# Start-up order, background conditioning start, Fourier pacing and weight release in a two-layer DiT kernel

A Trainium2 kernel in Tile, reviewed for correctness before it was run.

## The reference

~~~python
import math
import jax, jax.numpy as jnp
from jax import lax
import numpy as np
D_MODEL = 1024
BATCH = 1
SEQ = 256
DEPTH = 2
GRID_W = 64
CTX_LEN = 256
HEAD_DIM = 64
A_HEADS = 8
A_KV_HEADS = 2
A_GROUP = A_HEADS // A_KV_HEADS
B_HEADS = 4
B_V_DIM = 2 * HEAD_DIM
C_GROUPS = 4
C_GROUP_DIM = 128
N_BRANCH = 3
BRANCH_W = 512
A_Q_W = A_HEADS * HEAD_DIM
A_KV_W = A_KV_HEADS * HEAD_DIM
B_QK_W = B_HEADS * 2 * HEAD_DIM
B_V_W = B_HEADS * B_V_DIM
C_W = C_GROUPS * C_GROUP_DIM
GATE_W = N_BRANCH * D_MODEL
IN_W = A_Q_W + 2 * A_KV_W + 2 * B_QK_W + B_V_W + C_W + GATE_W
D_FF = ((8 * D_MODEL // 3 + 127) // 128) * 128
N_MOD = 9
Q_BLOCK = 128
ROPE_THETA = 10000.0
EPS = 1e-6
kernel_name = "hybrid_gqa_diffattn_fourier_macaron_dit"
def rmsnorm(x, g):
    xf = x.astype(jnp.float32)
    y = xf * lax.rsqrt(jnp.mean(xf * xf, axis=-1, keepdims=True) + EPS)
    return (y * g.astype(jnp.float32)).astype(x.dtype)
def modulate(x, shift, scale):
    return x * (1 + scale[:, None, :]) + shift[:, None, :]
def swiglu(x, wi, wo):
    g, u = jnp.split(x @ wi, 2, axis=-1)
    return (jax.nn.silu(g) * u) @ wo
def ffn_half(h, m, k, g_norm, wi, wo):
    hn = modulate(rmsnorm(h, g_norm), m[3 * k], m[3 * k + 1])
    return h + 0.5 * m[3 * k + 2][:, None, :] * swiglu(hn, wi, wo)
def axial_rope(n_tok):
    rows = n_tok // GRID_W
    row = jnp.repeat(jnp.arange(rows, dtype=jnp.float32), GRID_W)
    col = jnp.tile(jnp.arange(GRID_W, dtype=jnp.float32), rows)
    n_freq = HEAD_DIM // 4
    inv = jnp.power(ROPE_THETA, -jnp.arange(n_freq, dtype=jnp.float32) / n_freq)
    ang = jnp.concatenate([row[:, None] * inv, col[:, None] * inv], axis=-1)
    return jnp.cos(ang), jnp.sin(ang)
def apply_rope(x, cos, sin):
    shp = (1, x.shape[1]) + (1,) * (x.ndim - 3) + (x.shape[-1] // 2,)
    cs = cos.reshape(shp).astype(x.dtype)
    sn = sin.reshape(shp).astype(x.dtype)
    x1, x2 = jnp.split(x, 2, axis=-1)
    return jnp.concatenate([x1 * cs - x2 * sn, x1 * sn + x2 * cs], axis=-1)
def split_projection(z):
    sizes = (A_Q_W, A_KV_W, A_KV_W, B_QK_W, B_QK_W, B_V_W, C_W)
    idx = []
    o = 0
    for s in sizes:
        o += s
        idx.append(o)
    return jnp.split(z, idx, axis=-1)
def project_tokens(hn, w_in, qk_g, cos, sin):
    bn, n = hn.shape[:2]
    qa, ka, va, qb, kb, vb, uc, gl = split_projection(hn @ w_in)
    qa = rmsnorm(qa.reshape(bn, n, A_KV_HEADS, A_GROUP, HEAD_DIM), qk_g[0])
    ka = rmsnorm(ka.reshape(bn, n, A_KV_HEADS, HEAD_DIM), qk_g[1])
    va = va.reshape(bn, n, A_KV_HEADS, HEAD_DIM)
    qb = rmsnorm(qb.reshape(bn, n, B_HEADS, 2, HEAD_DIM), qk_g[2])
    kb = rmsnorm(kb.reshape(bn, n, B_HEADS, 2, HEAD_DIM), qk_g[3])
    vb = vb.reshape(bn, n, B_HEADS, B_V_DIM)
    if cos is not None:
        qa = apply_rope(qa, cos, sin)
        ka = apply_rope(ka, cos, sin)
        qb = apply_rope(qb, cos, sin)
        kb = apply_rope(kb, cos, sin)
    uc = uc.reshape(bn, n, C_GROUPS, C_GROUP_DIM)
    return qa, ka, va, qb, kb, vb, uc, gl
def gqa_attend(q, k, v):
    s = jnp.einsum('bqhgd,bkhd->bhgqk', q.astype(jnp.float32) * HEAD_DIM ** -0.5, k.astype(jnp.float32))
    p = jax.nn.softmax(s, axis=-1)
    return jnp.einsum('bhgqk,bkhd->bqhgd', p.astype(v.dtype), v)
def diff_attend(q, k, v, lam):
    s = jnp.einsum('bqhmd,bkhmd->bhmqk', q.astype(jnp.float32) * HEAD_DIM ** -0.5, k.astype(jnp.float32))
    p = jax.nn.softmax(s, axis=-1)
    p = p[:, :, 0] - lam * p[:, :, 1]
    return jnp.einsum('bhqk,bkhe->bqhe', p.astype(v.dtype), v)
def sweep_query_blocks(fn, q):
    bn, s = q.shape[:2]
    nb = s // Q_BLOCK
    blocks = jnp.moveaxis(q.reshape((bn, nb, Q_BLOCK) + q.shape[2:]), 1, 0)
    out = jnp.moveaxis(lax.map(fn, blocks), 0, 1)
    return out.reshape((bn, s) + out.shape[3:])
def diff_lambda(lp, lam_init):
    lpf = lp.astype(jnp.float32)
    return jnp.exp(jnp.sum(lpf[0] * lpf[1])) - jnp.exp(jnp.sum(lpf[2] * lpf[3])) + lam_init
def fourier_mix(u):
    f = jnp.fft.fft2(u.astype(jnp.float32), axes=(1, 3), norm='ortho')
    return jnp.real(f).astype(u.dtype)
def merge_branches(ya, yb, yc, gl, w_branch, w_out):
    bn, n = ya.shape[:2]
    br = jnp.stack([ya.reshape(bn, n, BRANCH_W), yb.reshape(bn, n, BRANCH_W), yc.reshape(bn, n, BRANCH_W)], axis=2)
    proj = jnp.einsum('bnie,ied->bnid', br, w_branch)
    gates = jax.nn.sigmoid(gl.reshape(bn, n, N_BRANCH, D_MODEL))
    return jnp.sum(gates * proj, axis=2) @ w_out
def setup_inputs(seed: int = 0) -> dict:
    key = jax.random.key(seed)
    ks = jax.random.split(key, 16)
    f32 = jnp.float32
    d = D_MODEL
    x = jax.random.normal(ks[0], (BATCH, SEQ, d), f32)
    c = jax.random.normal(ks[1], (BATCH, d), f32)
    ctx = jax.random.normal(ks[2], (BATCH, CTX_LEN, d), f32)
    c_ctx = jax.random.normal(ks[3], (d,), f32)
    w_ada = jax.random.normal(ks[4], (DEPTH, d, N_MOD * d), f32) * (0.5 * d ** -0.5)
    b_ada = jax.random.normal(ks[5], (DEPTH, N_MOD * d), f32) * 0.02
    norm_g = 1.0 + 0.05 * jax.random.normal(ks[6], (DEPTH, 3, d), f32)
    ffn_wi = jax.random.normal(ks[7], (DEPTH, 2, d, 2 * D_FF), f32) * d ** -0.5
    ffn_wo = jax.random.normal(ks[8], (DEPTH, 2, D_FF, d), f32) * D_FF ** -0.5
    w_in = jax.random.normal(ks[9], (DEPTH, d, IN_W), f32) * d ** -0.5
    qk_g = 1.0 + 0.05 * jax.random.normal(ks[10], (DEPTH, 4, HEAD_DIM), f32)
    diff_lam = 0.1 * jax.random.normal(ks[11], (DEPTH, 4, HEAD_DIM), f32)
    diff_subln_g = 1.0 + 0.05 * jax.random.normal(ks[12], (DEPTH, B_V_DIM), f32)
    w_branch = jax.random.normal(ks[13], (DEPTH, N_BRANCH, BRANCH_W, d), f32) * BRANCH_W ** -0.5
    w_out = jax.random.normal(ks[14], (DEPTH, d, d), f32) * d ** -0.5
    return {"x": x, "c": c, "ctx": ctx, "c_ctx": c_ctx, "w_ada": w_ada, "b_ada": b_ada,
            "norm_g": norm_g, "ffn_wi": ffn_wi, "ffn_wo": ffn_wo, "w_in": w_in, "qk_g": qk_g,
            "diff_lam": diff_lam, "diff_subln_g": diff_subln_g, "w_branch": w_branch, "w_out": w_out}
def reference(x, c, ctx, c_ctx, w_ada, b_ada, norm_g, ffn_wi, ffn_wo, w_in, qk_g,
              diff_lam, diff_subln_g, w_branch, w_out):
    cos, sin = axial_rope(x.shape[1])
    h, hc = x, ctx
    for l in range(DEPTH):
        last = l == DEPTH - 1
        ml = jnp.split(jax.nn.silu(c) @ w_ada[l] + b_ada[l], N_MOD, axis=-1)
        mc = jnp.split(jax.nn.silu(c_ctx)[None] @ w_ada[l] + b_ada[l], N_MOD, axis=-1)
        h = ffn_half(h, ml, 0, norm_g[l, 0], ffn_wi[l, 0], ffn_wo[l, 0])
        hc = ffn_half(hc, mc, 0, norm_g[l, 0], ffn_wi[l, 0], ffn_wo[l, 0])
        hn = modulate(rmsnorm(h, norm_g[l, 1]), ml[3], ml[4])
        hcn = modulate(rmsnorm(hc, norm_g[l, 1]), mc[3], mc[4])
        qa, ka, va, qb, kb, vb, uc, gl = project_tokens(hn, w_in[l], qk_g[l], cos, sin)
        qa_c, ka_c, va_c, qb_c, kb_c, vb_c, uc_c, gl_c = project_tokens(hcn, w_in[l], qk_g[l], None, None)
        lam_init = 0.8 - 0.6 * math.exp(-0.3 * l)
        lam = diff_lambda(diff_lam[l], lam_init)
        ka_all = jnp.concatenate([ka_c, ka], axis=1)
        va_all = jnp.concatenate([va_c, va], axis=1)
        kb_all = jnp.concatenate([kb_c, kb], axis=1)
        vb_all = jnp.concatenate([vb_c, vb], axis=1)
        ya = sweep_query_blocks(lambda qblk: gqa_attend(qblk, ka_all, va_all), qa)
        yb = sweep_query_blocks(lambda qblk: diff_attend(qblk, kb_all, vb_all, lam), qb)
        yb = rmsnorm(yb, diff_subln_g[l]) * (1.0 - lam_init)
        yc = fourier_mix(uc)
        h = h + ml[5][:, None, :] * merge_branches(ya, yb, yc, gl, w_branch[l], w_out[l])
        if not last:
            ya_c = gqa_attend(qa_c, ka_c, va_c)
            yb_c = rmsnorm(diff_attend(qb_c, kb_c, vb_c, lam), diff_subln_g[l]) * (1.0 - lam_init)
            yc_c = fourier_mix(uc_c)
            hc = hc + mc[5][:, None, :] * merge_branches(ya_c, yb_c, yc_c, gl_c, w_branch[l], w_out[l])
        h = ffn_half(h, ml, 2, norm_g[l, 2], ffn_wi[l, 1], ffn_wo[l, 1])
        if not last:
            hc = ffn_half(hc, mc, 2, norm_g[l, 2], ffn_wi[l, 1], ffn_wo[l, 1])
    return h
_drawn_inputs = setup_inputs
def setup_inputs(seed=0):
    import zlib
    import numpy as np
    out = dict(_drawn_inputs(seed))
    spreads = {}
    factors = {'norm_g': 2.842, 'qk_g': 8.0, 'diff_lam': 4.433, 'diff_subln_g': 6.854}
    for name, (base, spread) in spreads.items():
        noise = np.random.default_rng([zlib.crc32(name.encode()), seed]).standard_normal(out[name].shape)
        drawn = base * np.exp(spread * noise) if base else spread * noise
        out[name] = __import__('jax').numpy.asarray(drawn.astype(out[name].dtype))
    for name, factor in factors.items():
        out[name] = (out[name] * factor).astype(out[name].dtype)
    return out
~~~

## The kernel before

This version passed the check below.

Parts that the change does not touch are left out, as marked.

~~~python
import math
from contextlib import ExitStack, nullcontext
import numpy as np
import concourse.bass as bass
import concourse.tile as tile
from concourse import mybir
from concourse.masks import make_identity
F32 = mybir.dt.float32
F32R = mybir.dt.float32r
BF16 = mybir.dt.bfloat16
I32 = mybir.dt.int32
AF = mybir.ActivationFunctionType
ALU = mybir.AluOpType
AX = mybir.AxisListType
P = 128
D = 1024
KT = 8
SEQ = 256
CTX = 256
NTOK = SEQ + CTX
DEPTH = 2
DFF = 2816
NF = DFF // P
NF0 = 6
HD = 64
GRID_W = 64
EPS = 1e-6
RSQRT_MAGIC = float(0x5F3759DF)
RSQRT_SCALE = 13.337216752394747
RSQRT_POLY = (8.9940373, -12.00455029, 10.80903658, -5.14650815)
NU = 6
NA = 2
NRAW = 3
NK = SEQ // 2 + 1
URG = 300
PACE = [dict(order="u0 p0 c0 p1 c1 p2 c2 p3 c3 a0 p4 a1 p5 a2 a3 b0 r0 b1 b2 b3", queues=2, post=12.0, tt=1.2, h1=2.0, sa=4.5, sb=4.4, tr=1.7, sq=1.1, col=6.0, f=2.7, norm=2.5, ncol=2.5, slack=0.0),
        dict(order="u0 p0 p1 c0 p2 c1 c2 p3 a0 c3 p4 g0 p5 g1 a1 a2 g2 a3 g3 b0 r0 b1 b2 b3", queues=2, post=12.0, tt=1.2, h1=2.0, sa=3.2, sb=4.0, tr=1.7, sq=0.8, col=6.5, f=1.5, norm=4.0, ncol=5.0, slack=0.4)]
def _r(ap):
    return ap.bitcast(F32)
# ... lines 40 to 71 left out
class Task:
    def __init__(self, after=(), gen=None):
        self.after, self.gen = list(after), gen
        self.ready, self.done = 0.0, False
class Interleave:
    def __init__(self, queues, slack):
# ... lines 78 to 89 left out
    def head(self, q):
        while q and q[0].done:
            q.pop(0)
        return q[0] if q and all(a.done for a in q[0].after) else None
    def step(self, task):
        try:
            r = next(task.gen)
        except StopIteration:
            task.done = True
            return True
        if r is None:
# ... lines 101 to 107 left out
    def pump(self):
        for q in self.queues:
            k = self.head(q)
            while k and k.ready <= self.t and self.step(k) and k.done:
                k = self.head(q)
    def flush(self, tasks):
        while not all(k.done for k in tasks):
            heads = sorted((k for k in map(self.head, self.queues) if k), key=lambda k: k.ready)
            for k in heads:
# ... lines 117 to 127 left out
class WeightStream:
    def __init__(self, nc, pool, pieces, nraw, nhi):
        self.nc = nc
        self.pieces = pieces
        self.raw = [pool.tile([P, 1024], F32, name=f"wraw{i}") for i in range(nraw)]
        self.hi = [pool.tile([P, 512], F32R, name=f"whi{i}") for i in range(nhi)]
        self.lo = [pool.tile([P, 512], F32R, name=f"wlo{i}") for i in range(nhi)]
# ... lines 135 to 155 left out
    def next(self, key):
# ... lines 157 to 161 left out
        return self._parts(i)[1:]
    def done(self, n=1):
        self.freed += n
        self.ahead()
class Net:
    def __init__(self, ctx, tc, io):
        self.tc, self.nc, self.io = tc, tc.nc, io
        pool = ctx.enter_context(tc.tile_pool(name="sb", bufs=1))
        psum = ctx.enter_context(tc.tile_pool(name="ps", bufs=1, space=bass.MemoryType.PSUM))
        dram = ctx.enter_context(tc.tile_pool(name="dr", bufs=1, space=bass.MemoryType.DRAM))
        self.pool = pool
        self.mm = Rot([psum.tile([P, 512], F32, name=f"mm{i}") for i in range(4)])
        self.att = Rot([psum.tile([P, 512], F32, name=f"att{i}") for i in range(4)])
        self.park = dram.tile([P, KT, NTOK], F32, name="park")
        pool.tile([P, 8], F32, name="gap0")
        self.hn = [pool.tile([P, KT, NTOK], F32R, name=f"hn{i}") for i in range(2)]
        pool.tile([P, 8], F32, name="gap1")
        self.gt = Rot([pool.tile([P, 512], F32, name=f"gt{i}") for i in range(2)])
        self.e1 = Rot([pool.tile([P, 512], F32, name=f"e1{i}") for i in range(2)])
        self.ft = Rot(self.gt.items + self.e1.items)
        self.pack = Rot([pool.tile([P, 512], F32R, name=f"pack{i}") for i in range(2)])
        self.ada = [pool.tile([P, 72, 2], F32, name=f"ada{l}") for l in range(DEPTH)]
        self.small = pool.tile([P, 210], F32, name="small")
# ... lines 185 to 188 left out
        self.ident = pool.tile([P, P], F32, name="ident")
        self.identr = pool.tile([P, P], F32R, name="identr")
        self.ones = pool.tile([P, P], F32, name="ones")
        self.acol = pool.tile([P, KT, 2], F32, name="acol")
        self.gcol = [pool.tile([P, KT, 2], F32, name=f"gcol{i}") for i in range(2)]
        self.ssum = [pool.tile([P, 256], F32, name=f"ssum{i}") for i in range(2)]
        self.sm = Rot([pool.tile([P, 24], F32, name=f"sm{i}") for i in range(10)])
        self.rope = pool.tile([P, 4, 2, 2, 64], F32, name="rope")
        self.gq = pool.tile([P, 4, 64], F32, name="gq")
        self.nlam = pool.tile([P, 1], F32, name="nlam")
        self.subc = pool.tile([P, 1], F32, name="subc")
# ... lines 200 to 203 left out
    def region(self, tag, dt, name):
        return self.pool.tile([P, 8, 512], dt, name=f"{tag}_{name}", tag=tag)
# ... lines 206 to 236 left out
    def mm3(self, out, lhs, rhs, first, last):
# ... lines 238 to 241 left out
        mm(out, ll, rh, start=False, stop=last)
    def cond_region(self, name, after=None):
        nc = self.nc
        t = self.region("ya", F32, name)
# ... lines 246 to 259 left out
    def bg_plan(self, n):
        self.bg_n, self.bg_done, self.bg_time = n, 0, 0
        self.bg_total = 512 * (2 * NF + 2 * (KT - 3) + KT)
    def during(self, w):
        self.bg_time += w
        while self.bg_done < self.bg_n and self.bg_done < math.ceil(self.bg_n * self.bg_time / self.bg_total):
# ... lines 266 to 291 left out
    def norm_scale(self, l, k, n, kt=slice(0, KT)):
        a, w = (3 * k + 1) * KT, kt.stop - kt.start
        self.nc.vector.scalar_tensor_tensor(
            self.acol[:, kt, :n], self.ada[l][:, a + kt.start:a + kt.stop, :n], 1.0,
            self.ng[:, l, k, kt].unsqueeze(2).to_broadcast([P, w, n]), op0=ALU.add, op1=ALU.mult)
    def gate_col(self, l, k, f, n):
        self.nc.vector.tensor_scalar(self.gcol[k % 2][:, :, :n], self.ada[l][:, (3 * k + 2) * KT:(3 * k + 3) * KT, :n], f,
                                     None, op0=ALU.mult)
    def norm_apply(self, l, k, kt, half, r):
        nc = self.nc
        c = _half(half)
        t = self.ft.next()[:, :256]
        nc.vector.scalar_tensor_tensor(t, self.h[:, kt, c], self.acol[:, kt, half:half + 1], r, op0=ALU.mult, op1=ALU.mult)
        b = self.ada[l][:, 3 * k * KT + kt, half:half + 1]
        hi, lo = self.hn[0][:, kt, c], self.hn[1][:, kt, c]
# ... lines 307 to 317 left out
    def raw_apply(self, kt):
        nc = self.nc
        hi, lo = (x[:, kt, 2:258] for x in self.raw_hn)
        h, a = self.h[:, kt, 0:256], self.acol[:, kt, 0:1]
        nc.scalar.activation(hi, h, AF.Copy, scale=a)
        nc.vector.scalar_tensor_tensor(lo, h, a, _r(hi), op0=ALU.mult, op1=ALU.subtract)
# ... lines 324 to 330 left out
    def norm_steps(self, l, k, half):
        yield 0.0, 0.0, self.pace["norm"]
        dg = self.ft.next()[:, :256]
        with self.urgent():
            self.col_scale(self.ssum[half], D, dg)
        yield 0.2, 1.2, self.pace["ncol"]
        r = self.spread_cols(dg)
        for kt in range(KT):
# ... lines 339 to 347 left out
    def ffn(self, l, j, halves, near, after):
        nc, W = self.nc, self.stream
        N = 256 * len(halves)
# ... lines 351 to 358 left out
        def gu(f, parts):
            pg, pu = self.mm.next(), self.mm.next()
            ws = {}
            for i, (a, b) in enumerate(parts):
                for x, ps in enumerate((pg, pu)):
                    for kt in range(KT):
                        if i == 0 and kt % 4 == 0:
                            ws[x, kt // 4] = W.next(("wi", l, j, f, x))
                        wh, wl = ws[x, kt // 4]
                        s = slice(kt % 4 * P, kt % 4 * P + P)
                        if f < early:
                            rhs = [x[:, kt, :] for x in self.raw_hn]
                            self.mm3(ps[:, 0:258], (wh[:, s], wl[:, s]), rhs, kt == 0, kt == KT - 1)
                        else:
                            self.mm3(ps[:, a:b], (wh[:, s], wl[:, s]), self.hn_rhs(kt, a, b), kt == 0, kt == KT - 1)
                        if i == len(parts) - 1 and kt % 4 == 3:
                            W.done()
                            self.during(N // 2)
            silu_mul(f, pg, pu)
        def silu_mul(f, pg, pu):
            t = self.ft.next()[:, :N]
            hi, lo = hid_slot(f)
            if f < early:
                r, c, gs = self.ssum[1], self.sm.next(), self.ft.next()
                g0, u0 = gs[:, 0:N], gs[:, N:2 * N]
                nc.vector.tensor_copy(c[:, 0:1], pg[:, 0:1])
                nc.vector.tensor_copy(c[:, 1:2], pu[:, 0:1])
                nc.vector.tensor_tensor(g0, pg[:, 2:258], r, op=ALU.mult)
                nc.vector.tensor_tensor(u0, pu[:, 2:258], r, op=ALU.mult)
                nc.scalar.activation(g0, g0, AF.Identity, bias=c[:, 0:1])
                nc.scalar.activation(t, g0, AF.Tanh, scale=0.5)
                nc.vector.scalar_tensor_tensor(t, t, 1.0, g0, op0=ALU.add, op1=ALU.mult)
                nc.vector.scalar_tensor_tensor(t, u0, c[:, 1:2], t, op0=ALU.add, op1=ALU.mult)
                self.split(hi, lo, t)
                return
            nc.scalar.activation(t, pg[:, :N], AF.Tanh, scale=0.5)
            nc.vector.scalar_tensor_tensor(t, t, 1.0, pg[:, :N], op0=ALU.add, op1=ALU.mult)
            nc.vector.tensor_tensor(t, t, pu[:, :N], op=ALU.mult)
            self.split(hi, lo, t)
        def first_pair():
            ps = [[self.mm.next() for _ in range(2)] for _ in range(2)]
            for h in range(2):
                for f in range(2):
                    for x in range(2):
                        for i in range(2):
                            wh, wl = W.next(("wi", l, j, f, x, h))
                            for y in range(2):
                                kt = 4 * h + 2 * i + y
                                s = slice(y * P, y * P + P)
                                self.mm3(ps[f][x], (wh[:, s], wl[:, s]), self.hn_rhs(kt, 0, N), kt == 0, kt == KT - 1)
                            W.done()
                        self.during(N // 2)
                    if h == 1:
                        silu_mul(f, *ps[f])
        def part(ps, ws, key, free, fs, a, b, first, last):
            n = len(fs) // 2
            for i, f in enumerate(fs):
                if len(ws) == i // n:
                    ws.append(W.next(key))
                wh, wl = ws[i // n]
                s = slice(i % n * P, i % n * P + P)
                hi, lo = hid_slot(f)
                self.mm3(ps[:, a:b], (wh[:, s], wl[:, s]), (hi[:, a:b], lo[:, a:b]),
                         first and i == 0, last and i == len(fs) - 1)
                if free and i % n == n - 1:
                    W.done()
        F0, F1, F2 = range(NF0), range(NF0, NF0 + 8), range(NF0 + 8, NF)
        def wo(m, groups):
            po = self.mm.next()
            for i, (x, fs) in enumerate(groups):
                part(po, [], ("wo", l, j, m, x), True, fs, 0, N, i == 0, i == len(groups) - 1)
                self.during(N)
            for half in halves:
                self.update(m, half, po, g)
        for f in range(NF):
            if l == j == 0 and f < 2:
                if f == 0:
                    first_pair()
            else:
                gu(f, [(0, 256), (256, 512)] if f < 2 and N == 512 else [(0, N)])
            if f == 0 and early:
                for kt in range(KT):
                    self.norm_apply(l, 2, kt, 0, self.ssum[1])
            if f == 1:
                near()
            if f == NF0 + 2:
                self.gate_col(l, k, 0.25, len(halves))
                fin, self.fin = self.fin, lambda m, half: None
                for m in range(KT):
                    wo(m, ((0, F0),))
                self.fin = fin
        rest = ((1, F1), (2, F2))
        if j == 0:
            pre = lambda: self.norm_scale(l, 1, 2)
        elif l + 1 < DEPTH:
            pre = lambda: self.norm_scale(l + 1, 0, 2)
        if len(halves) == 1:
            for m in range(KT):
                wo(m, rest)
            after(0)
            return
# ... lines 460 to 516 left out
    def unit_proj(self, l, u, kv_only, run, first, needs, post):
        W = self.stream
        c0 = [0, 0]
        if kv_only:
            c0[1] = 256 if u < NA else 128
        banks = [[self.mm.next() for _ in range(2)] for _ in range(2)]
        ws = [None] * KT
        for kts in [(k,) for k in range(KT - 3)] + [range(KT - 3, KT)]:
            for half in range(2):
                if half == 1:
                    yield first
                for kt in kts:
                    if half == 0:
                        ws[kt] = W.next(("win", l, u, kt // 2))
                    wh, wl = ws[kt]
                    s = slice(c0[half], 384)
                    for tt in range(2):
                        c = self.tok(half, tt)
                        self.mm3(banks[half][tt][:, s], (self.hn[0][:, kt, c], self.hn[1][:, kt, c]),
                                 (wh[:, s], wl[:, s]), kt == 0, kt == KT - 1)
                    if half == 1:
                        W.done()
                    yield 6 * (384 - c0[half]) / 2400, 0.5 * half
        yield needs
        run.start(post, self.unit_post(u, banks, c0))
    def unit_post(self, u, ps, c0s):
        nc = self.nc
# ... lines 544 to 572 left out
        kd = 4 if is_a else 2
        cost, lat = 7.0, self.pace["post"]
        for half in range(2):
            c0, a0, n, v, a = c0s[half], a0s[half], ns[half], vv[half], aa[half]
            nc.vector.tensor_tensor(v, v, yy[half], op=ALU.mult)
            kinds = ((0, 0, 4), (1, 4, 5)) if is_a else ((2, 0, 2), (3, 2, 4))
# ... lines 579 to 591 left out
            for tt in range(2):
                c = slice(tt * P, tt * P + P)
                pq, pk = self.pack.next(), self.pack.next()
                cols = []
                if c0 == 0:
                    if is_a:
                        t = pq.rearrange("p (a x d) -> p a x d", a=4, d=HD)
# ... lines 599 to 611 left out
                yield 0.0, cost, lat
                cost, lat = 0.5, self.pace["tt"]
                pe = len(cols) * 0.11
                while cols:
# ... lines 616 to 621 left out
                yield pe, 0.0, 0.3
            cost, lat = 0.004 * 2 * ns[1] * HD, self.pace["h1"]
    def scores(self, half, st, q, kd, kl, e, qts):
        nc = self.nc
# ... lines 626 to 650 left out
    def att_a(self, j, half, pr, e):
# ... lines 652 to 656 left out
        for x, qts in enumerate(((0,), (1,)) if half == 0 else ((0, 1),)):
            for p, rc in self.scores(half, st, 2 * pr + e, 4, 5, slots[x], qts):
                nc.vector.tensor_scalar(p, p, rc, None, op0=ALU.mult)
                es.append(p)
        yield 0.43 * w, 1.1 * w, self.pace["sa"]
        pt, = yield from self.PT.get(1)
        self.spread(half, es, pt)
        self.ep.put(slots)
        yield 0.43 * w, 0.6 * w, self.pace["tr"]
        dg = yield from self.dg.get(1)
        o = self.att.next()[:, 0:256]
# ... lines 668 to 682 left out
    def att_b(self, b, half):
# ... lines 684 to 688 left out
        for qts in ((0,), (1,)) if half == 0 else ((0, 1),):
# ... lines 690 to 697 left out
            self.ep.put(slots[1:])
            yield 0.85, 2.4, self.pace["sb"]
        pt, = yield from self.PT.get(1)
        self.spread(half, es, pt)
        self.ep.put(held)
        yield 0.43 * w, 0.6 * w, self.pace["tr"]
        slots = yield from self.ep.get(1)
        o = self.att.next()[:, 0:256]
# ... lines 706 to 713 left out
        nc.vector.tensor_scalar(t, o, self.subc, None, op0=ALU.mult)
        yield 0.107 * 3 * nk, 0.5, self.pace["sq"]
        dg = yield from self.dg.get(1)
        self.col_scale(sq, P, dg[0])
        yield 0.2, 1.2, self.pace["col"]
        r = self.spread_cols(dg[0])
        self.dg.put(dg)
        nc.vector.tensor_tensor(t, t, r, op=ALU.mult)
        self.split(self.yb[:, b, c], self.yb[:, 4 + b, c], t)
        self.ep.put(slots)
        yield 0.45, 0.7, 0.0
    def load_tables(self):
        w = 2 * NK
        self.tabs = [self.mg[:, x, :w] for x in range(2)] + [self.mg[:, 2, 0:256]]
        for x in range(2):
            self.nc.gpsimd.dma_start(self.tabs[x], self.io["dftn"][:, x, :])
        self.nc.gpsimd.dma_start(self.tabs[2], self.io["dftc"])
    def split_tables(self):
        w = 2 * NK
        for x, t in enumerate(self.tabs):
            hi, lo = (self.pt[:, x, :w], self.pt[:, 2 + x, :w]) if x < 2 else (self.pt[:, 4, :256], self.pt[:, 4, 256:])
            self.tc.keep_in_program_order(self.nc.scalar.copy(hi, t))
            self.nc.vector.tensor_tensor(lo, t, _r(hi), op=ALU.subtract)
    def uc_proj(self, l, halves, hn1):
        W = self.stream
        banks = [[self.mm.next() for _ in range(2)] for _ in halves]
        ws = [None] * KT
        for kts in (range(KT - 2), (KT - 2,), (KT - 1,)):
            for half in range(2):
                if half == 1 and kts[0] == 0 and 1 in halves:
                    yield hn1
                if half == 0 and kts[0] == KT - 2:
                    self.split_tables()
                for kt in kts:
                    if half == 0:
                        ws[kt] = W.next(("uc", l, kt // 2))
                    if half in halves:
                        for tt in range(2):
                            c = self.tok(half, tt)
                            self.mm3(banks[half][tt], (self.hn[0][:, kt, c], self.hn[1][:, kt, c]), ws[kt], kt == 0, kt == KT - 1)
                    if half == 1:
                        W.done()
                    yield 1.28 * (half in halves), 0.6 * half
        for half in halves:
            for tt in range(2):
                t = 2 * half + tt
                self.split(self.u1[:, t, :], self.u1[:, 4 + t, :], banks[half][tt])
    def fourier(self, g, half, s):
        nc = self.nc
        ps = self.att.next()[:, 0:2 * NK]
        gc = slice(g * P, g * P + P)
        for tt in range(2):
            t = 2 * half + tt
            self.mm3(ps, (self.u1[:, t, gc], self.u1[:, 4 + t, gc]), (self.pt[:, tt, 0:2 * NK], self.pt[:, 2 + tt, 0:2 * NK]),
                     tt == 0, tt == 1)
        parts = self.ya[:, s, :], self.ya[:, s + 1, :]
        hi, lo = (x[:, 0:2 * NK] for x in parts)
        self.split(hi, lo, ps)
        pos, neg = slice(NK + 1, 2 * NK), slice(2 * NK, 3 * NK - 1)
        nc.scalar.mul(parts[0][:, neg], _r(hi[:, pos]), -1.0)
        nc.vector.tensor_scalar(parts[1][:, neg], _r(lo[:, pos]), -1.0, None, op0=ALU.mult)
        yield 0.64, 0.5, self.pace["f"]
        po = self.att.next()[:, 0:256]
        cos = [bass.AP(x.tensor, x.offset, [x.ap[0], [1, 2], [1, P]]) for x in parts]
        sin = [x[:, NK:3 * NK].rearrange("p (a b) -> p a b", a=2)[:, :, 0:P] for x in parts]
        for x, rhs in enumerate((cos, sin)):
            self.mm3(po, (self.pt[:, 4, x * P:x * P + P], self.pt[:, 4, 256 + x * P:256 + x * P + P]), rhs, x == 0, x == 1)
        c = _half(half)
        self.split(self.yb[:, g, c], self.yb[:, 4 + g, c], po)
        yield 0.64, 0.4, 0.0
    def gemm8(self, ps, key, rhs):
        W = self.stream
        for kt in range(KT):
            if kt % 4 == 0:
                wh, wl = W.next(key)
            s = slice(kt % 4 * P, kt % 4 * P + P)
            self.mm3(ps, (wh[:, s], wl[:, s]), rhs(kt), kt == 0, kt == KT - 1)
            if kt % 4 == 3:
                W.done()
            if kt % 2 == 1:
                yield 6 * ps.shape[-1] / 2400, 0.6 * (kt % 4 == 3)
    def branch(self, l, i, y, mp, N, first, last, needs):
        nc, W = self.nc, self.stream
        early = i == 1 and "g" in PACE[l]["order"]
        pgs = []
        for x in range(0 if early else 2):
            pgs.append(self.mm.next()[:, :N])
            yield from self.gemm8(pgs[x], ("gate", l, i, 2 * mp + x), lambda kt: self.hn_rhs(kt, 0, N))
        yield needs
        for x in range(2):
            m = 2 * mp + x
            pp = self.mm.next()[:, :N]
            wh, wl = W.next(("wbr", l, i, mp))
            for kt in range(4):
                s = slice(kt * P, kt * P + P)
                self.mm3(pp, (wh[:, s], wl[:, s]), (y[:, kt, :N], y[:, 4 + kt, :N]), kt == 0, kt == 3)
                if kt == 1:
                    yield 6 * N / 2400, 0.0
            W.done()
            if early:
                t = self.mg[:, m, N:2 * N]
            else:
                t = self.gt.next()[:, :N]
                nc.scalar.activation(t, pgs[x], AF.Tanh, scale=0.5)
            mg = self.mg[:, m, :N]
            if first:
                nc.vector.scalar_tensor_tensor(mg, t, 1.0, pp, op0=ALU.add, op1=ALU.mult)
            else:
                nc.vector.scalar_tensor_tensor(t, t, 1.0, pp, op0=ALU.add, op1=ALU.mult)
                nc.vector.tensor_tensor(mg, mg, t, op=ALU.add)
                if last:
                    self.split(self.u0[:, m, :N], self.u1[:, m, :N], mg)
            yield 6 * N / 2400, N / 800 * (1 if first else 3 if last else 2)
    def gates(self, l, mp, N):
        for x in range(2):
            m = 2 * mp + x
            ps = self.mm.next()[:, :N]
            yield from self.gemm8(ps, ("gate", l, 1, m), lambda kt: self.hn_rhs(kt, 0, N))
            self.nc.scalar.activation(self.mg[:, m, N:2 * N], ps, AF.Tanh, scale=0.5)
    def reload(self, l):
        self.h = self.region("h", F32, f"h{l}")
        for i in range(4):
            self.nc.gpsimd.dma_start(self.h[:, 2 * i:2 * i + 2, :], self.park[:, 2 * i:2 * i + 2, :])
    def out_proj(self, l, halves, after):
        W = self.stream
        g = self.gcol[1]
        n = 256 * len(halves)
        tail = 5 if len(halves) == 2 else KT
        pair = 2 if len(halves) == 1 else 0
        if pair:
            pos = [self.mm.next() for _ in range(pair)]
            w = [[W.next(("wout", l, m)) for _ in range(2)] for m in range(pair)]
            for x in range(2):
                for m in range(pair):
                    wh, wl = w[m][x]
                    for y in range(4):
                        kt = 4 * x + y
                        s = slice(y * P, y * P + P)
                        self.mm3(pos[m][:, :n], (wh[:, s], wl[:, s]), (self.u0[:, kt, :n], self.u1[:, kt, :n]),
                                 kt == 0, kt == KT - 1)
            W.done(2 * pair)
            for m in range(pair):
                self.update(m, 0, pos[m], g)
        for m in range(pair, tail):
            po = self.mm.next()
            for _ in self.gemm8(po[:, :n], ("wout", l, m), lambda kt: (self.u0[:, kt, :n], self.u1[:, kt, :n])):
                pass
            for half in halves:
                self.update(m, half, po, g)
        ws = {}
        for half in halves:
            c = _half(half)
            for m in range(tail, KT):
                po = self.mm.next()
                for kt in range(KT):
                    if half == 0 and kt % 4 == 0:
                        ws[m, kt // 4] = W.next(("wout", l, m))
                    wh, wl = ws[m, kt // 4]
                    s = slice(kt % 4 * P, kt % 4 * P + P)
                    self.mm3(po[:, c], (wh[:, s], wl[:, s]), (self.u0[:, kt, c], self.u1[:, kt, c]), kt == 0, kt == KT - 1)
                    if half == 1 and kt % 4 == 3:
                        W.done()
                self.update(m, half, po, g)
            after(half)
# ... lines 878 to 894 left out
    def mixer(self, l):
        last = l == DEPTH - 1
        halves = (0,) if last else (0, 1)
        N = 256 * len(halves)
        self.pace = PACE[l]
        nqs = self.pace["queues"]
        run = Interleave(1 + nqs, self.pace["slack"])
        self.mixer_start(l)
        self.load_tables()
# ... lines 904 to 927 left out
        for key, _ in self.mixer_steps(l):
# ... lines 929 to 940 left out
                _, i, mp = key
                y, needs = ((self.ya, ya), (self.yb, yb), (self.yb, fourier))[i]
                gen = self.branch(l, i, y, mp, N, i == 2, i == 1, needs)
            run.run(gen)
            step[key].done = True
    def ffn_pieces(self, l, j):
        ks = []
        if l == j == 0:
            ks += [("wi", l, j, f, x, h) for h in range(2) for f in range(2) for x in range(2)]
        for f in range(NF):
            if l or j or f >= 2:
                ks += [("wi", l, j, f, 0), ("wi", l, j, f, 1)]
            if f == NF0 + 2:
                ks += [("wo", l, j, m, 0) for m in range(KT)]
        for m in range(KT):
            ks += [("wo", l, j, m, 1), ("wo", l, j, m, 2)]
        return ks
    def piece(self, key):
        io = self.io
        n = 1024
        if key[0] == "wo":
            l, j, m, x = key[1:]
            f0, n = ((0, NF0 * P), (NF0, 1024), (NF0 + 8, 1024))[x]
            ap = io["wo"][l, j, m][:, f0 * P:f0 * P + n]
        elif len(key) == 6:
            n = 512
            ap = io["wi"][key[1:5]][:, 512 * key[5]:512 * key[5] + 512]
        else:
            ap = io[key[0]]
            for i in key[1:]:
                ap = ap[i]
            n = 768 if key[0] == "win" else n
        return (key, ap, n)
    def start(self):
        nc, io = self.nc, self.io
        ccol = self.ccol
        scol = self.pool.tile([P, KT, 2], F32, name="scol")
        nc.vector.memset(self.ones, 1.0)
        nc.sync.dma_start(self.small, io["small"])
        self.h = self.region("h", F32, "start")
        rows = self.region("pt", F32, "start")
        chunks = []
        for i, tag in enumerate(("mg", "yb", "u0", "u1")):
            t = self.region(tag, F32, "start")
            for a, b in (((0, 1), (1, 2), (2, 4), (4, 6), (6, 8)) if i == 0 else ((0, 2), (2, 4), (4, 6), (6, 8))):
                nc.sync.dma_start(t[:, a:b, :], io["wst"][i][:, a:b, :])
                if (i, b) == (1, KT):
                    for x in range(4):
                        nc.sync.dma_start(self.h[:, 2 * x:2 * x + 2, :], io["h"][:, 2 * x:2 * x + 2, :])
            chunks.append(t)
        nc.scalar.activation(scol, ccol, AF.Tanh, scale=0.5)
        nc.vector.scalar_tensor_tensor(scol, scol, 1.0, ccol, op0=ALU.add, op1=ALU.mult)
        nc.vector.tensor_scalar(scol, scol, 0.5, None, op0=ALU.mult)
        make_identity(nc, self.ident)
        ps = {}
        def dots(i, kts):
            if kts[0] == 0:
                ps[i] = self.mm.next()
            for kt in kts:
                nc.tensor.matmul(ps[i][:2, :], scol[:, kt, :], chunks[i][:, kt, :], start=kt == 0, stop=kt == KT - 1)
            if kts[-1] == KT - 1:
                nc.scalar.copy(rows[:2, i, :], ps[i][:2, :])
        def columns(i):
            mod, hf = 1 - i % 2, i // 2
            pc = self.mm.next()
            for x in range(4):
                nc.tensor.transpose(pc[:, 2 * x:2 * x + 2], rows[:2, i, x * P:x * P + P], self.ident[:2, :2])
            a = mod * KT + 4 * hf
            nc.vector.tensor_tensor(self.ada[0][:, a:a + 4, :], pc[:, 0:8].rearrange("p (a c) -> p a c", c=2),
                                    self.bada[:, 0, a:a + 4].unsqueeze(2).to_broadcast([P, 4, 2]), op=ALU.add)
        def apply(hf):
            ks = slice(4 * hf, 4 * hf + 4)
            self.norm_scale(0, 0, 2, ks)
            for kt in range(ks.start, ks.stop):
                for half in range(2):
                    self.norm_apply(0, 0, kt, half, r[:, _half(half)])
        sq = self.region("ya", F32, "squares")
        two = [sq[:, 2 * i:2 * i + 2, :] for i in range(4)]
        add = lambda y, x: nc.vector.tensor_tensor(y, y, x, op=ALU.add)
        for i in range(4):
            nc.scalar.activation(two[i], self.h[:, 2 * i:2 * i + 2, :], AF.Square)
        for y, x in ((0, 1), (2, 3), (0, 2)):
            add(two[y], two[x])
        add(sq[:, 0, :], sq[:, 1, :])
        dg = self.e1.next()
        warm = self.att.next()
        with self.tc.manual_schedule(engines={mybir.EngineType.PE}):
            for i in range(8):
                nc.tensor.matmul(warm[:, 0:P], self.ones, self.ones, start=True, stop=True)
            dots(0, range(8))
            dots(1, range(4))
            columns(0)
            dots(1, range(4, 8))
            dots(2, range(4))
            columns(1)
            bank = self.att.next()
            for i in range(4):
                nc.tensor.matmul(bank[:, i:i + 1], sq[:, 0, i * P:i * P + P], self.ones[:, 0:1], start=True, stop=True)
            x, y, z = (self.sm.next()[:, 0:4] for _ in range(3))
            self.rsqrt(y, x, bank[:, 0:4], D, z)
            for i in range(4):
                nc.vector.tensor_scalar(dg[:, i * P:i * P + P], self.ident, y[:, i:i + 1], None, op0=ALU.mult)
            dots(2, range(4, 8))
            r = self.att.next()
            nc.tensor.matmul(r, self.ones, dg, start=True, stop=True)
            apply(0)
            dots(3, (0, 1))
            columns(2)
            nc.vector.tensor_copy(self.identr, self.ident)
            dots(3, range(2, 8))
            columns(3)
            apply(1)
    def build(self):
        nc, io = self.nc, self.io
        both = (0, 1)
        keys = []
        for l in range(DEPTH):
            keys += self.ffn_pieces(l, 0) + [k for _, p in self.mixer_steps(l) for k in p] + [("wout", l, m) for m in range(KT)]
            keys += self.ffn_pieces(l, 1)
        self.stream = WeightStream(nc, self.pool, [self.piece(k) for k in keys], 3, 7)
        self.start()
        self.cond_region("c0", self.acol[:, KT - 1, 0:1])
        self.bg_queue(0, (2, 3, 4, 5, 6, 7), both)
        def park(m, half):
            nc.gpsimd.dma_start(self.park[:, m, _half(half)], self.h[:, m, _half(half)])
            self.stat(m, half)
        for l in range(DEPTH):
            last = l == DEPTH - 1
            halves = (0,) if last else both
            if last:
                self.bg_queue(1, (3, 4), both)
                self.bg_queue(1, (5, 6, 7, 8), (0,))
            def near():
                self.head_scalars(l)
            self.fin = park
            self.bg_plan(len(self.bg))
            self.ffn(l, 0, both, near, lambda half: self.norm_half(l, 1, half) if half == 0 else None)
            self.gate_col(l, 1, 0.5, len(halves))
            with self.tc.manual_schedule(engines={mybir.EngineType.PE}):
                self.mixer(l)
            self.fin = self.stat
            self.norm_scale(l, 2, len(halves))
            if last:
                self.raw_start(l)
                def stat_raw(m, half):
                    self.raw_apply(m)
                    self.stat(m, half)
                self.fin = stat_raw
            self.out_proj(l, halves, (lambda half: self.raw_norm(l)) if last else lambda half: self.norm_half(l, 2, half))
            if not last:
                self.cond_region("c1")
                self.bg_queue(0, (8,), both)
                self.bg_queue(1, (0, 1, 2), both)
                self.bg_plan(len(self.bg))
                self.ffn(l, 1, both, lambda: None, lambda half: self.norm_half(1, 0, half))
            else:
                def fin(m, half):
                    nc.sync.dma_start(io["out"][:, m, :], self.h[:, m, 0:256])
                self.fin = fin
                self.bg_plan(0)
                self.ffn(l, 1, (0,), lambda: None, lambda half: None)
def _order():
    return np.concatenate([np.arange(P), np.arange(SEQ - 1, P - 1, -1)])
def _tables():
    rows = SEQ // GRID_W
    row = np.repeat(np.arange(rows, dtype=np.float32), GRID_W)
    col = np.tile(np.arange(GRID_W, dtype=np.float32), rows)
    nfr = HD // 4
# ... lines 1109 to 1128 left out
def _layout(a):
    a = {k: np.asarray(v) for k, v in a.items()}
    L = DEPTH
# ... lines 1132 to 1162 left out
def kernel(**inputs):
# ... lines 1164 to 1167 left out
    io = {k: nc.dram_tensor(f"in_{k}", v.shape, mybir.dt.from_np(v.dtype), kind="ExternalInput").ap() for k, v in arrays.items()}
    io["out"] = nc.dram_tensor("out_0", (P, KT, SEQ), F32, kind="ExternalOutput").ap()
# ... lines 1170 to 1177 left out
~~~

## The change

The change shortens the start-up path and smooths the mixer. The background conditioning region is opened only after the first pair of FFN column blocks. The load of h and the first modulation dot products are reordered so that the PE has work while the row statistics are computed. In the mixer, each Fourier task first waits a paced interval for its inputs, and a branch weight is released after the branch result has been evacuated.

~~~diff
--- before.py
+++ after.py
@@ -406,11 +406,11 @@
                                 kt = 4 * h + 2 * i + y
                                 s = slice(y * P, y * P + P)
                                 self.mm3(ps[f][x], (wh[:, s], wl[:, s]), self.hn_rhs(kt, 0, N), kt == 0, kt == KT - 1)
                             W.done()
-                        self.during(N // 2)
                     if h == 1:
                         silu_mul(f, *ps[f])
+            self.cond_region("c0", self.acol[:, KT - 1, 0:1])
         def part(ps, ws, key, free, fs, a, b, first, last):
             n = len(fs) // 2
             for i, f in enumerate(fs):
                 if len(ws) == i // n:
@@ -759,8 +759,9 @@
                 t = 2 * half + tt
                 self.split(self.u1[:, t, :], self.u1[:, 4 + t, :], banks[half][tt])
     def fourier(self, g, half, s):
         nc = self.nc
+        yield 0.0, 1.2, self.pace["f"]
         ps = self.att.next()[:, 0:2 * NK]
         gc = slice(g * P, g * P + P)
         for tt in range(2):
             t = 2 * half + tt
@@ -808,9 +809,8 @@
                 s = slice(kt * P, kt * P + P)
                 self.mm3(pp, (wh[:, s], wl[:, s]), (y[:, kt, :N], y[:, 4 + kt, :N]), kt == 0, kt == 3)
                 if kt == 1:
                     yield 6 * N / 2400, 0.0
-            W.done()
             if early:
                 t = self.mg[:, m, N:2 * N]
             else:
                 t = self.gt.next()[:, :N]
@@ -822,8 +822,9 @@
                 nc.vector.scalar_tensor_tensor(t, t, 1.0, pp, op0=ALU.add, op1=ALU.mult)
                 nc.vector.tensor_tensor(mg, mg, t, op=ALU.add)
                 if last:
                     self.split(self.u0[:, m, :N], self.u1[:, m, :N], mg)
+            W.done()
             yield 6 * N / 2400, N / 800 * (1 if first else 3 if last else 2)
     def gates(self, l, mp, N):
         for x in range(2):
             m = 2 * mp + x
@@ -983,9 +984,9 @@
         for i, tag in enumerate(("mg", "yb", "u0", "u1")):
             t = self.region(tag, F32, "start")
             for a, b in (((0, 1), (1, 2), (2, 4), (4, 6), (6, 8)) if i == 0 else ((0, 2), (2, 4), (4, 6), (6, 8))):
                 nc.sync.dma_start(t[:, a:b, :], io["wst"][i][:, a:b, :])
-                if (i, b) == (1, KT):
+                if (i, b) == (2, 4):
                     for x in range(4):
                         nc.sync.dma_start(self.h[:, 2 * x:2 * x + 2, :], io["h"][:, 2 * x:2 * x + 2, :])
             chunks.append(t)
         nc.scalar.activation(scol, ccol, AF.Tanh, scale=0.5)
@@ -1018,10 +1019,10 @@
         two = [sq[:, 2 * i:2 * i + 2, :] for i in range(4)]
         add = lambda y, x: nc.vector.tensor_tensor(y, y, x, op=ALU.add)
         for i in range(4):
             nc.scalar.activation(two[i], self.h[:, 2 * i:2 * i + 2, :], AF.Square)
-        for y, x in ((0, 1), (2, 3), (0, 2)):
-            add(two[y], two[x])
+        for x in range(1, 4):
+            add(two[0], two[x])
         add(sq[:, 0, :], sq[:, 1, :])
         dg = self.e1.next()
         warm = self.att.next()
         with self.tc.manual_schedule(engines={mybir.EngineType.PE}):
@@ -1032,23 +1033,24 @@
             columns(0)
             dots(1, range(4, 8))
             dots(2, range(4))
             columns(1)
+            dots(2, (4, 5, 6))
             bank = self.att.next()
             for i in range(4):
                 nc.tensor.matmul(bank[:, i:i + 1], sq[:, 0, i * P:i * P + P], self.ones[:, 0:1], start=True, stop=True)
             x, y, z = (self.sm.next()[:, 0:4] for _ in range(3))
             self.rsqrt(y, x, bank[:, 0:4], D, z)
             for i in range(4):
                 nc.vector.tensor_scalar(dg[:, i * P:i * P + P], self.ident, y[:, i:i + 1], None, op0=ALU.mult)
-            dots(2, range(4, 8))
+            dots(2, (7,))
+            dots(3, (0, 1, 2))
             r = self.att.next()
             nc.tensor.matmul(r, self.ones, dg, start=True, stop=True)
             apply(0)
-            dots(3, (0, 1))
             columns(2)
             nc.vector.tensor_copy(self.identr, self.ident)
-            dots(3, range(2, 8))
+            dots(3, range(3, 8))
             columns(3)
             apply(1)
     def build(self):
         nc, io = self.nc, self.io
@@ -1058,9 +1060,8 @@
             keys += self.ffn_pieces(l, 0) + [k for _, p in self.mixer_steps(l) for k in p] + [("wout", l, m) for m in range(KT)]
             keys += self.ffn_pieces(l, 1)
         self.stream = WeightStream(nc, self.pool, [self.piece(k) for k in keys], 3, 7)
         self.start()
-        self.cond_region("c0", self.acol[:, KT - 1, 0:1])
         self.bg_queue(0, (2, 3, 4, 5, 6, 7), both)
         def park(m, half):
             nc.gpsimd.dma_start(self.park[:, m, _half(half)], self.h[:, m, _half(half)])
             self.stat(m, half)
~~~

## The check

The check is the build for the chip, then a run in the instruction-level simulator with its race detector on. The run must end, and the outputs must be finite and agree with the reference within bounds. The ways it can end:

A. it passes
B. a data race: two accesses to the same memory (SBUF, PSUM or DRAM) that nothing orders, a PSUM bank conflict among them
C. a semaphore race: a wait that different increments can meet, or an increment or clear that is not ordered with a wait and can change what the wait sees
D. deadlock or hang: instructions wait on each other for ever, whether the build finds the cycle, the simulator stops, or the run times out
E. NaN or inf turns up in an output or on the way
F. wrong values: finite, but they differ from the reference by more than the check allows
G. a read of memory that was never written or still holds another tile's data, or an access out of bounds
H. the build refuses the kernel: no space, an operand or instruction that the hardware rules do not allow, or a check of the builder such as low-precision accumulation
I. the chip stops the program with an error

## The review, before the run

**Start-up PSUM.** `mm` rotates over four banks.
- `dots(0)` takes mm0, `dots(1)` mm1, `columns(0)` mm2, `dots(2)` mm3 and `columns(1)` mm0.
- `dots(3,(0,1,2))` then takes mm1, which was copied out to `rows` after `dots(1)` ended. `columns(2)` takes mm2 and `columns(3)` mm3.
- The open group of `dots(2)` in mm3 spans the `bank` matmuls, which use an `att` bank. The open group of `dots(3)` in mm1 spans `r` (att) and `columns(2)` (mm2).
- No `start=True` lands in a bank with an open group.
- The pieces 0–3, (4,5,6), (7,) and (0,1,2), 3–7 cover each kt once. Only kt 0 starts and only kt 7 stops and copies.

**Start-up data.**
- `(i, b) == (2, 4)` is met exactly once, so h is loaded once, before the Square activations that read it.
- The chain `add(two[0], two[x])` for x = 1..3 gives the same sum as the tree, up to rounding.
- `apply(0)` still follows `columns(0)` and `columns(1)`, and `apply(1)` follows `columns(2)` and `columns(3)`.

**Region "ya".** The tag has one slot. The order of first writes stays squares, c0, the mixer's ya, c1. The squares are last read by the `bank` matmuls, which precede `first_pair`, so c0 cannot block its own predecessor. `acol[:, KT - 1, 0:1]` still holds layer 0's first scale at the new call, since `pre` rewrites it much later.

**Weight stream.** In `branch`, `W.done()` still precedes the next `W.next`. The only yield between `next` and `done` is the old one at `kt == 1`; no queued task shown uses the stream. The count at each `next` is unchanged, and only the place where `ahead()` emits work moves.

**Fourier.** The new `yield 0.0, 1.2, self.pace["f"]` has the same three-value form as other yields. It comes before `self.att.next()`, so no bank is held across it. `ps` is still consumed by `split` before the next yield. Scratch `ya[:, s]` is held across the same single yield as before. Branch 2 still waits through `yield needs`. A later writer of `u1`, `pt` or `ya` that relied on timing instead of `after` could be exposed, but the task lists look built to prevent that.

**Least trusted: the background budget.** `bg_queue` now runs before `cond_region`. That is safe only if it merely appends, which the unchanged `bg_plan(len(self.bg))` suggests.

The removed `during(N // 2)` ran 8 times at 256, which is 2048. `bg_total` is 512·(44+10+8) = 31744, and the calls reached it: 44·512 from the gate/up blocks, 8·512 from the first `wo` group and presumably 12·512 from the rest, 32768 in all. In the first FFN those calls now sum to 30720, a share of 0.9677.

With n items, `ceil(0.9677 n)` run. For n = 12 all 12 run. For n = 48, only 47 run unless the hidden FFN tail drains the queue. The item left would belong to modulation 7, which `norm_scale(l, 2, ...)` reads after the mixer. Unwritten `ada` columns would then surface as NaN.

The early deadline holds. `gate_col` at f = 8 needs modulation 2, one sixth of the work, and 7·1024/31744 = 0.226 has been credited by then. Layer 0's second FFN and layer 1's first FFN keep their full credit.

Neither the item size nor a final drain is visible. Removing the calls together with the move shows the author was following this mechanism, which favours a queue that still empties. The rest of the change is order-preserving.

Chances: A 0.53, B 0.03, C 0.01, D 0.04, E 0.15, F 0.05, G 0.12, H 0.06, I 0.01.

Forecast: A

## The result

The version read memory that it had not written, or went out of bounds.

~~~text
RuntimeError: Attempt to read data for sbuf tensor ada0_82 (id: 14) accessed memory that's partially uninitialized
~~~

## The repair

A later version passed the same check. Against the failing version:

~~~diff
--- before.py
+++ after.py
@@ -391,18 +391,21 @@
                 nc.vector.scalar_tensor_tensor(t, u0, c[:, 1:2], t, op0=ALU.add, op1=ALU.mult)
                 self.split(hi, lo, t)
                 return
             nc.scalar.activation(t, pg[:, :N], AF.Tanh, scale=0.5)
             nc.vector.scalar_tensor_tensor(t, t, 1.0, pg[:, :N], op0=ALU.add, op1=ALU.mult)
             nc.vector.tensor_tensor(t, t, pu[:, :N], op=ALU.mult)
             self.split(hi, lo, t)
         def first_pair():
             ps = [[self.mm.next() for _ in range(2)] for _ in range(2)]
+            with self.tc.high_priority(offset=60):
+                W.ahead()
+            self.bg_total -= 4 * N
             for h in range(2):
                 for f in range(2):
                     for x in range(2):
                         for i in range(2):
                             wh, wl = W.next(("wi", l, j, f, x, h))
                             for y in range(2):
                                 kt = 4 * h + 2 * i + y
                                 s = slice(y * P, y * P + P)
                                 self.mm3(ps[f][x], (wh[:, s], wl[:, s]), self.hn_rhs(kt, 0, N), kt == 0, kt == KT - 1)
~~~

## Why

The fault is in the pacing arithmetic of the background queue, which fills the later `ada[0]` columns during layer 0's first FFN.

`during` runs items only while `self.bg_done < math.ceil(self.bg_n * self.bg_time / self.bg_total)`. The whole queue is therefore run only if the weights passed to `during` bring `bg_time` close enough to `bg_total`.

`bg_plan` sets `self.bg_total = 512 * (2 * NF + 2 * (KT - 3) + KT)`, which is 512 · (44 + 10 + 8) = 31744. In the passing version the sum was:
- `first_pair`: 2 · 2 · 2 = 8 calls of `during(N // 2)` with N = 512, which is 2048.
- `gu` for f = 2 to 21: 20 blocks, each 4 calls of 256, which is 20480.
- The first group of `wo`: 8 calls of 512, which is 4096.
- The tail of the FFN, whose lines are left out: 12 · 512 = 6144, where the `2 * (KT - 3)` term counts 10 · 512.

With that tail these add up to 32768, which reaches 31744.

The change deletes the call in `first_pair` and leaves `bg_total` as it was. The sum becomes 30720, which is 30/31 of the total. The limit becomes ceil(30n/31), so floor(n/31) items of n are never run in this FFN. Up to 30 items nothing is lost; from 31 on, at least one is. On this account the queue held at least 31 items. The count is not printed.

The queue was filled by `self.bg_queue(0, (2, 3, 4, 5, 6, 7), both)`. If items run in that order, the last ones belong to modulation 7, columns 56 to 63 of `ada[0]`. After the mixer, `self.norm_scale(l, 2, len(halves))` reads exactly those columns, before layer 0's second FFN runs any further items. Part of the slice written and part not agrees with "partially uninitialized" for `ada0_82`. The message names only the tile, so which instruction read it, and which columns were missing, is not settled.

In the repair, `self.bg_total -= 4 * N` does the work. It subtracts 2048, exactly the removed credit, so the sum of 30720 covers a total of 29696 and the ceiling reaches n. This is a cure: all queued columns are produced in the same FFN as before. `bg_plan` sets `bg_total` anew for each FFN and `first_pair` runs only for `l == j == 0`, so the subtraction does not leak into later plans.

`with self.tc.high_priority(offset=60):` and `W.ahead()` concern the emission of weight pieces. Nothing printed shows them writing an `ada` column, so they are unlikely to bear on the message.

The repaired version keeps everything else of the change and passes. That clears `bg_queue` being called before `cond_region`, the new start-up order, the extra yield in `fourier` and the later `W.done()` in `branch`.

The repair with its first two lines left out would probably pass too (not run).

## On a chip

Yes, by the code: the missing items are never run before the read, so the modulation would be computed from whatever bytes that part of SBUF held, giving wrong outputs with nothing to stop the program. No chip run is shown.

## The review in hindsight

The review named the cause and chose another letter. It counted the 2048 removed, set 30720 against 31744, found the share 0.9677, worked out that 48 items would leave one behind and pointed at `norm_scale(l, 2, ...)` as the reader.

The step that went wrong is "Removing the calls together with the move shows the author was following this mechanism, which favours a queue that still empties." That assumed a matching adjustment or a drain out of sight. The diff showed neither: `bg_total` was unchanged and no drain was added. The review had itself found that the old calls reached the total and that the calls left do not, which is strong evidence that emptying rested on the calls removed. The item count and any final drain lie in lines left out, so the outcome could not be proved, but the weight belonged on failure.

A second slip is "Unwritten `ada` columns would then surface as NaN." The simulator refused the read itself, so the chance given to E belonged with G.

It was right that moving `bg_queue` ahead of `cond_region`, the start-up reorder, the Fourier yield and the `W.done()` move are harmless: the repaired version keeps them all and passes.

## What to carry to other kernels

When work is spread by a ratio of credit to a fixed total, sum every credit call and compare the sum with the total after each edit. Removing a call without reducing the total can leave the end of the queue unrun, and the ceiling can hide this while the queue is short. If the old sum reached the total, treat reaching it as required until a drain is found. Then look for the first reader of the last queued item.
